# A change to a kernel

A Trainium2 kernel in raw Bass. Each change is traced through the code before it is run; then its result is given, and at the end why.

## The inputs

From the reference program:

~~~python
D_MODEL = 1024
BATCH = 1
SEQ = 512
DEPTH = 2
PLE_DIM = 256
HEAD_DIM = 64
SB_WIDTH = D_MODEL // 4
SB_HEADS = SB_WIDTH // HEAD_DIM
MLA_WIDTH = D_MODEL // 2
MLA_HEADS = MLA_WIDTH // HEAD_DIM
MLA_NOPE_DIM = 64
MLA_ROPE_DIM = 32
MLA_V_DIM = HEAD_DIM
MLA_Q_RANK = 384
MLA_KV_RANK = 256
CONV_WIDTH = D_MODEL // 4
CONV_K = 3
MIX_WIDTH = SB_WIDTH + MLA_WIDTH + CONV_WIDTH
IN_SIZES = (SB_WIDTH, SB_WIDTH, SB_WIDTH,
            MLA_Q_RANK, MLA_KV_RANK, MLA_ROPE_DIM,
            CONV_WIDTH, CONV_WIDTH, CONV_WIDTH)
IN_WIDTH = sum(IN_SIZES)
D_FF = 2816
Q_BLOCK = 128
ROPE_BASE = 10000.0
EPS = 1e-6
NEG_INF = -1e30
DEPTH_2 = 1
POOL_WINDOWS = (2, 4, 8, 16)
POOL_GROUPS = len(POOL_WINDOWS)
POOL_WIDTH = D_MODEL // 2
POOL_GROUP_DIM = POOL_WIDTH // POOL_GROUPS
RNN_WIDTH = D_MODEL
RNN_HEADS = 16
RNN_HEAD_DIM = RNN_WIDTH // RNN_HEADS
RNN_CONV = 4
LRU_C = 8.0
D_FF_2 = 3 * D_MODEL
FFN_CONV = 3
N_BRANCH = 2
RMS_EPS = 1e-6
IN_POOL = POOL_WIDTH
def setup_inputs(seed=0):
    out = dict(first_inputs(seed))
    for name, value in second_inputs(seed + 1).items():
        if name != "x":
            out[name + "_2"] = value
    return out
def setup_inputs(seed=0):
    import zlib
    import numpy as np
    out = dict(_drawn_inputs(seed))
    spreads = {}
    factors = {'g_mla_q': 7.43,
     'g_mla_kv': 4.621,
     'g_ffn2_post': 2.736,
     'g_ple_pre': 3.691,
     'g_mix_post_2': 2.882,
     'pool_scale_2': 3.359,
     'b_rg_gates_2': 50.554,
     'g_ffn_post_2': 3.14,
     'ffn_conv_b_2': 8.0,
     'g_ple_gate_2': 8.0,
     'g_ple_post_2': 6.029,
     'conv_b_2': 3.296}
    for name, (base, spread) in spreads.items():
        noise = np.random.default_rng([zlib.crc32(name.encode()), seed]).standard_normal(out[name].shape)
        drawn = base * np.exp(spread * noise) if base else spread * noise
        out[name] = __import__('jax').numpy.asarray(drawn.astype(out[name].dtype))
    for name, factor in factors.items():
        out[name] = (out[name] * factor).astype(out[name].dtype)
    return out
~~~

## The kernel

This version passes the check below. Parts that the changes do not touch are left out, as marked.

~~~python
from contextlib import ExitStack
import numpy as np
import concourse.bass as bass
from concourse import mybir
F32 = mybir.dt.float32
F32R = mybir.dt.float32r
I32 = mybir.dt.int32
ACT = mybir.ActivationFunctionType
ALU = mybir.AluOpType
AXX = mybir.AxisListType.X
P = 128
T = 512
TC = T // P
D = 1024
DC = D // P
LAYERS = 2
# ... lines 17 to 25 left out
ROPE = 32
QK = HD + ROPE
# ... lines 28 to 35 left out
HALF = T // 2
# ... lines 37 to 39 left out
    def done(self, *events):
        self.count += self.step
        for event in events:
            assert self.table.get(event, self.count) == self.count, event
            self.table[event] = self.count
        return self.handle, self.step
    def at(self, *event):
        return self.handle, self.table[event] if self.counted else 1
# ... lines 48 to 64 left out
STAGES = ("ffn", "mix", "ffn", "ple") * LAYERS + ("mix2", "ffn", "ple")
LAST = len(STAGES) - 1
# ... lines 67 to 70 left out
        self.a, self.units, self.place = a, [], {}
        for s, kind in enumerate(STAGES):
# ... lines 73 to 84 left out
        source = self.a[name][layer, first:first + k * P, col:col + width]
        return source.rearrange("(k p) n -> p k n", p=P), (k, width)
    def heads(self, name, layer, first, width, lo, hi):
        source = self.a[name][layer, first:first + P, :].rearrange("p (h c) -> p h c", c=width)
# ... lines 89 to 91 left out
        gate, up, down, width, shift = (
            ("w_up_2", "w_up_2", "w_down_2", FF2, FF2) if s > 8 else
            ("w1_gate", "w1_up", "w1_down", FF, 0) if s % 4 == 0 else ("w2_gate", "w2_up", "w2_down", FF, 0))
# ... lines 95 to 117 left out
        def gate(c):
            for kp in range(4):
                self.add((s, "gate", c, kp), self.rows("w_ple_gate" + tail, l, 2 * kp * P, 2, c * 512, 512))
        for part in ((lambda: gate(0), proj, lambda: gate(1)) if s == LAST else (proj, lambda: gate(0), lambda: gate(1))):
# ... lines 122 to 138 left out
        tile, before, last, ring = [], [], {}, 0
# ... lines 140 to 148 left out
def build_program(nc, a, consts_dram, out):
    with ExitStack() as ctx:
# ... lines 151 to 158 left out
        def at(name, shape, dt, offset):
            return nc.alloc_sbuf_tensor_at(name, shape, dt, offset=int(offset))
# ... lines 161 to 165 left out
        X = sb("X", [P, DC, T])
        HH = sb("HH", [P, DC, T], F32R)
        HL = sb("HL", [P, DC, T], F32R)
# ... lines 169 to 172 left out
        R = sb("R", [P, T])
        RP = sb("RP", [P, T])
        G = [sb(f"G{i}", [P, T]) for i in range(2)]
        U = [sb(f"U{i}", [P, T]) for i in range(2)]
# ... lines 177 to 186 left out
        ones = consts[:, P:2 * P]
# ... lines 188 to 191 left out
        inv_count = consts[:, 8 * P + 1:8 * P + 17]
        inv = consts[:, 8 * P:8 * P + 1]
# ... lines 194 to 201 stand in the diff
        HIDL = hid_tile("HIDL", [P, 24, T], 48, F32R)
        Y = hid_tile("Y", [P, DC, T], 0)
# ... lines 204 to 228 left out
        rows32 = slice(HD, HD + ROPE)
        PTOK = hid_tile("PTOK", [P, TC, PLE], 44)
        PTL = hid_tile("PTL", [P, 2, T], 44, F32R)
# ... lines 232 to 237 stand in the diff
            WL.append(hid_tile(f"WL{NSPLIT + i}", [P, UNIT], kb + 4, F32R))
        LX = hid_tile("LX", [P, DC, T], 0)
# ... lines 240 to 253 left out
        ps = [ctx.enter_context(nc.psum_tensor(f"ps{i}", [P, T], F32)) for i in range(8)]
# ... lines 255 to 257 left out
        pe = sem("s_tensor")
        act = sem("s_scalar")
        vec = sem("s_vector")
# ... lines 261 to 270 left out
        W = Weights(a)
        tile_of, before_in_tile = W.tiles()
        first_units = [W.first(s) for s in range(len(STAGES))]
# ... lines 274 to 280 left out
        for part in second_rows:
# ... lines 282 to 289 left out
        def pre_gain(s, n):
            if s > 7:
                return gain(("g_mix_pre", "g_ffn_pre", "g_ple_gate")[s - 8], s, n)
            return gain(("g_ffn1_pre", "g_mix_pre", "g_ffn2_pre", "g_ple_pre")[s % 4], s, n)
        def post_gain(s, n):
            if s > 7:
                return gain(("g_mix_post", "g_ffn_post", "g_ple_post")[s - 8], s, n)
            return gain(("g_ffn1_post", "g_mix_post", "g_ffn2_post", "g_ple_post")[s % 4], s, n)
        def col2(name, n):
            return par[:, cs[name] + n:cs[name] + n + 1]
        def groups(s):
# ... lines 301 to 329 stand in the diff
                e.wait_ge(*pe.at("unit", W[s - 1, "down", (11, 5, 9, 13)[tile_of[u] - NSPLIT]]))
            elif s and STAGES[s - 1] == "mix":
                e.wait_ge(*pe.at("unit", W[s - 1, "out", 0]))
            elif before_in_tile[u] is not None:
                e.wait_ge(*pe.at("unit", before_in_tile[u]))
        def split_high(e, u):
            n = W.size(u)
            e.wait_ge(*landed[u % NRAW].at(u))
            tiles_free(e, u)
            e.activation(WH[tile_of[u]][:, 0:n], raw[u % NRAW][:, 0:n], ACT.Copy).then_inc(*high.done((u,)))
        def split_low(e, u):
            n = W.size(u)
            e.wait_ge(*high.at(u))
            e.tensor_tensor(WL[tile_of[u]][:, 0:n], raw[u % NRAW][:, 0:n], WH[tile_of[u]][:, 0:n].bitcast(F32),
                            ALU.subtract).then_inc(*low.done((u,)))
# ... lines 345 to 428 left out
        def tensor_start(e):
            e.wait_ge(*identity_in.at("identity"))
            for h in range(2):
# ... lines 432 to 438 stand in the diff
                                           ident)
                    if n % 2:
                        last.then_inc(*pe.done(("x_turned", h, n // 2)))
                if h == 0:
# ... lines 443 to 465 stand in the diff
                e.wait_ge(*low.at(u))
                for i, bank in enumerate(banks):
                    for wait in free[i] if kp == 0 else ():
                        e.wait_ge(*wait)
                    for j in range(2):
                        kc = 2 * kp + j
                        if i == 0:
                            e.wait_ge(*vec.at("h_low", s, 1, kc))
# ... lines 474 to 481 left out
        def tensor_first_group(e, s, name, cols, free, between=None):
            units = first_units[s]
            for h in range(2):
                for kp, u in enumerate(units):
# ... lines 486 to 488 left out
                    for i in range(4):
# ... lines 490 to 492 left out
                        for j in range(2):
                            kc = 2 * kp + j
                            if i == 0:
                                e.wait_ge(*vec.at("h_low", s, h, kc))
# ... lines 497 to 502 left out
                        if s and h == 0 and kp == 1 and i == 1:
# ... lines 504 to 522 stand in the diff
                for wait in ready(k):
# ... lines 524 to 549 left out
        def tensor_last_rows(e, s, units, operand, ready, free):
# ... lines 551 to 553 left out
            for h in range(2):
                order = ([(k, b) for k in held for b in range(4)] + [(k, b) for b in range(4, DC) for k in held]
                         if h == 0 else [(k, b) for b in range(DC) for k in held])
                for k, b in order:
                    u = units[k]
                    if h == 0 and b == 0:
                        e.wait_ge(*low.at(u))
# ... lines 561 to 567 stand in the diff
                                wide_l[:, part(h)], False, k == nk - 1, h == 1)
# ... lines 569 to 575 left out
        def tensor_ffn(e, s):
            n_groups = groups(s)
            def cols(i, j):
                first = (i % 2) * 512 + j * 256 + (i // 2) * P
# ... lines 580 to 596 left out
        def tensor_embeddings(e, s, c, first_bank, free):
            u = W[s, "proj", c]
            e.wait_ge(*low.at(u))
            e.wait_ge(*vec.at("tokens_low", s, 1))
            for i in range(4):
                b = first_bank + i
                for wait in free[i]:
                    e.wait_ge(*wait)
                for j in range(2):
                    w = wide(i, j)
                    last = trio(e, ps[b][:], high_of(u)[:, w], low_of(u)[:, w], PTH[:, j, :], PTL[:, j, :],
                                j == 0, j == 1)
                last.then_inc(*pe.done(*[("embedding", s, 4 * c + i)] + ([("unit", u)] if i == 3 else [])))
                if c == 0 and i == 1 and s < LAST:
# ... lines 611 to 621 stand in the diff
            for h in range(2):
                for i in range(4):
                    b = 4 + i
                    if h:
                        e.wait_ge(*vec.at("gated", s, 0, b))
                    else:
                        e.wait_ge(*(act.at("x_scale", s) if b == 7 else act.at("embedding", s, b)))
# ... lines 629 to 641 left out
        def tensor_last(e, s):
            tensor_first_group(e, s, "gate", wide, rows_free(s - 1), lambda: tensor_tokens(e, s, 5, PTOK2))
            tensor_embeddings(e, s, 0, 4, [[act.at("y_scale", s - 1, 1)], [vec.at("tokens_low", s, 0)],
                                           [vec.at("tokens_low", s, 1)], [act.at("x_scale", s)]])
            tensor_embeddings(e, s, 1, 0, [[vec.at("gated", s, b)] for b in range(4)])
            for i in range(4):
                b = 4 + i
                e.wait_ge(*act.at("embedding", s, i))
                for kp in range(4):
# ... lines 651 to 653 left out
                    for j in range(2):
                        kc = 2 * kp + j
                        w = wide(i, j)
                        last = trio(e, ps[b][:], high_of(u)[:, w], low_of(u)[:, w], HH[:, kc, :], HL[:, kc, :],
                                    kc == 0, kc == DC - 1)
                    events = ([("gate", s, b)] if kp == 3 else []) + ([("unit", u)] if i == 3 else [])
# ... lines 660 to 666 stand in the diff
        def tensor_mix(e, s):
            def in_group(no, cols, banks, free, after=None):
                tensor_group(e, s, f"in{no}", [W[s, "in", no, kp] for kp in range(4)], cols, banks, free, after)
            def narrow(i, j):
                return slice(j * 256 + i * P, j * 256 + i * P + P)
            def with_rope(i, j):
                first = j * 512 + (i * P if i < 3 else 320)
# ... lines 674 to 821 left out
        def tensor_mix2(e, s):
# ... lines 823 to 842 left out
            def pair(n):
                return lambda: [gates(n), gates(n + 1)]
# ... lines 845 to 863 left out
        def tensor_store(e):
            for half in range(2):
                for t in range(TC):
# ... lines 867 to 872 left out
                    last.then_inc(*pe.done(("out", half, t)))
        def ln_exp_table(e):
            e.preload_act_table_set("natural_log_exp_and_others")
        def inverse_root(e, dst, source, width, *event):
# ... lines 877 to 947 stand in the diff
                {"ffn": scalar_ffn, "mix": scalar_mix, "mix2": scalar_mix2, "ple": scalar_last if s == LAST else scalar_ple}[kind](e, s)
            for t in range(TC):
                e.wait_ge(*pe.at("out", 0, t))
                e.activation(otok[:, t, 0:512], ps[t][:], ACT.Copy).then_inc(*act.done(("out", 0, t)))
        def scalar_start(e):
            copies = []
            first = 0
            for name, k in layer_rows:
                source = a[name] if len(a[name].shape) == 3 else a[name].rearrange("l (a n) -> l a n", a=1)
                copies.append((ptile[first:first + k, 0:LAYERS, :], source.rearrange("l a (r p) -> (a r) l p", p=P)))
                first += k
            for i, part_rows in enumerate(second_rows):
                first = 0
                for name, k in part_rows:
                    source = a[name][0]
                    source = (source.rearrange("(a r p) -> (a r) p", a=1, p=P) if len(source.shape) == 1
                              else source.rearrange("a (r p) -> (a r) p", p=P))
                    copies.append((ptile[first:first + k, LAYERS + i, :], source))
                    first += k
            for n, (target, source) in enumerate(copies):
                last = n == len(copies) - 1
                e.dma_start(target, source).then_inc(*params_in.done(("params",) if last else ("param", n)))
# ... lines 970 to 987 stand in the diff
                e.activation(table[:], table[:], ACT.Sin).then_inc(*act.done((name,)))
            e.wait_ge(*consts_in.at("consts"))
            for i, c0 in enumerate((0, 5 * P, 6 * P)):
                e.activation(masks[:, i, :], consts[:, c0:c0 + P], ACT.Copy).then_inc(*act.done(("masks", i)))
# ... lines 992 to 1024 left out
        def scalar_sigmoid(e, s, n, columns, event):
            e.wait_ge(*vec.at("gated", *event[1:]))
            e.activation(Y[:, n, columns], Y[:, n, columns], ACT.Sigmoid).then_inc(*act.done(event))
        def scalar_ple(e, s):
# ... lines 1029 to 1034 left out
            for n in range(4):
                scalar_sigmoid(e, s, n, slice(0, T), ("gate", s, n))
            split_high(e, rest[2])
            split_high(e, rest[3])
# ... lines 1039 to 1054 stand in the diff
            scalar_tokens(e, s, 5)
            scalar_x_scale(e, s)
            for kp in range(2):
                split_high(e, W[s, "gate", 1, kp])
            for c in range(2):
                for n in range(4 * c, 4 * c + 4):
                    e.wait_ge(*pe.at("embedding", s, n))
                    e.activation(E[:, n, :], ps[(4 + n) % 8][:], ACT.Copy).then_inc(*act.done(("embedding", s, n)))
# ... lines 1063 to 1070 left out
        def scalar_mix(e, s):
# ... lines 1072 to 1105 left out
            for b in range(2):
                e.wait_ge(*pe.at("q_nope", s, b))
                for q in range(2):
                    e.activation(QM[0:HD, 2 * b + q, :], ps[b][q * HD:(q + 1) * HD, :], ACT.Copy,
                                 scale=QK ** -0.5).then_inc(*act.done(("q_nope", s, b) if q else ("q_nope", s, b, 0)))
# ... lines 1111 to 1253 left out
        def stt(e, o, in0, scalar, in1, op0, op1):
            return e.scalar_tensor_tensor(out=o, in0=in0, scalar=scalar, in1=in1, op0=op0, op1=op1)
# ... lines 1256 to 1262 left out
        def vector_start(e):
            e.memset(eps[:], EPS)
            e.memset(tiny[:], 1e-37)
# ... lines 1266 to 1272 stand in the diff
            for i, w in enumerate(widths):
                e.wait_ge(*pe.at("params", i))
                e.tensor_copy(par[:, first:first + w], ps[i][:, 0:w]).then_inc(*vec.done(("param", i)))
                first += w
            e.wait_ge(*vec.at("param", len(widths) - 1))
            for l in range(LAYERS):
                for name in ("g_ffn1_post", "g_ffn2_post"):
                    c = l * widths[0] + cp[name]
# ... lines 1281 to 1301 stand in the diff
            e.wait_ge(*consts_in.at("consts"))
            e.wait_ge(*vec.at("angle", 0))
            e.tensor_scalar(ang[:], ang[:], inv, None, ALU.mult).then_inc(*vec.done(("angle",)))
            for name, t, quarter in (("sin", sinT, 0.0), ("cos", cosT, 0.25)):
                e.wait_ge(*(vec.at("angle") if name == "sin" else vec.at("sin")))
                e.tensor_scalar(turns[:], ang[:], 1.0 / TWO_PI, quarter, ALU.mult, ALU.add).then_inc(*vec.done((name, 0)))
                e.wait_ge(*vec.at(name, 0))
                e.tensor_scalar(turns[:], turns[:], MAGIC, MAGIC, ALU.add, ALU.subtract).then_inc(*vec.done((name, 1)))
                e.wait_ge(*vec.at(name, 1))
                stt(e, t[:], turns[:], -C1, ang[:], ALU.mult, ALU.add).then_inc(*vec.done((name, 2)))
                for i, c in enumerate((-C2, -C3)):
                    e.wait_ge(*vec.at(name, 2 + i))
                    stt(e, t[:], turns[:], c, t[:], ALU.mult, ALU.add).then_inc(*vec.done((name, 3 + i)))
                e.wait_ge(*vec.at(name, 4))
# ... lines 1316 to 1365 stand in the diff
                e.tensor_tensor(PTL[:, c, :], ps[bank + c][:], PTH[:, c, :].bitcast(F32), ALU.subtract
                                ).then_inc(*vec.done(("tokens_low", s, c)))
        def scaled(e, o, bank, s, *event):
            return e.tensor_tensor(o, ps[bank][:], R[:], ALU.mult).then_inc(*vec.done(event))
# ... lines 1370 to 1424 left out
        def vector_gate(e, s, n, columns, *event):
            e.wait_ge(*pe.at("gate", *event))
            e.tensor_tensor(Y[:, n, columns], ps[n][:, columns], R[:, columns], ALU.mult).then_inc(*vec.done(
                ("gated", *event)))
        def vector_gated(e, s, n, columns, gate, *events):
            e.wait_ge(*act.at("gate", *gate))
            e.tensor_tensor(Y[:, n, columns], Y[:, n, columns], E[:, n, columns], ALU.mult).then_inc(*vec.done(*events))
        def vector_ple(e, s):
# ... lines 1433 to 1437 left out
            e.wait_ge(*act.at("x_scale", s))
            for n in range(4):
                vector_gate(e, s, n, slice(0, T), s, n)
            split_low(e, rest[2])
# ... lines 1442 to 1455 stand in the diff
            vector_tokens(e, s, 5)
            split_low(e, W[s, "gate", 1, 0])
            e.wait_ge(*act.at("x_scale", s))
            for n in range(4):
# ... lines 1460 to 1468 stand in the diff
            for n in range(DC):
                if n >= 4:
                    vector_gate(e, s, n, slice(0, T), s, n)
                vector_gated(e, s, n, slice(0, T), (s, n), ("y", s, n))
                e.wait_ge(*vec.at("y", s, n))
                e.tensor_tensor(X[:, n, :], X[:, n, :], Y[:, n, :], ALU.add).then_inc(*vec.done(("x_out", n)))
        def vector_mix(e, s):
# ... lines 1476 to 1506 left out
            for c in range(5):
                g, scale = ((gain("g_mla_q", s, c), RP) if c < 3 else (gain("g_mla_kv", s, c - 3), U[1]))
# ... lines 1509 to 1609 left out
            def turned(n):
                hd, i, b = n // TC, n % TC, n % 2
                e.wait_ge(*pe.at("turned", s, n))
                if hd > 1:
                    e.wait_ge(*pe.at("lat_values", s, hd - 2))
                e.tensor_copy(PT[hd % 2][:, 0:i + 1, i * P:(i + 1) * P],
                              ps[2 + b][:, 0:(i + 1) * P].rearrange("p (j c) -> p j c", j=i + 1)
                              ).then_inc(*vec.done(("turned", s, n)))
# ... lines 1618 to 1640 left out
        def vector_mix2(e, s):
# ... lines 1642 to 1776 left out
            fetch(3)
# ... lines 1778 to 1809 stand in the diff
            e.wait_ge(*act.at("latent_square", s, 2))
            e.wait_ge(*pool.at("q_pair", s))
            e.tensor_tensor(CS[:, 0, :], CS[:, 0, :], CS[:, 2, :], ALU.add).then_inc(*pool.done(("q_squares", s)))
            e.wait_ge(*act.at("latent_square", s, 4))
            e.tensor_tensor(CS[:, 3, :], CS[:, 3, :], CS[:, 4, :], ALU.add).then_inc(*pool.done(("kv_squares", s)))
            for m in range(ROUNDS):
                j, b = key_tile(m), m % 2
                if 0 < j < TC - 1:
                    rest = slice((j + 1) * P, T)
                    e.wait_ge(*vec.at("sb_running", s, m))
                    e.wait_ge(*pe.at("sb_sum", s, m - 1))
                    if m > 1 and 0 < key_tile(m - 1) < TC - 1:
                        e.wait_ge(*pool.at("sb_running", s, m - 1))
                    e.tensor_tensor(SS[b][:, rest], SS[1 - b][:, rest], SP[b][:, rest], ALU.add
                                    ).then_inc(*pool.done(("sb_running", s, m)))
# ... lines 1825 to 1882 left out
    half = ROPE // 2
# ... lines 1884 to 1906 left out
~~~

## The check

Each version is built for the chip and then run in the instruction-level simulator with its race detector on. The run must end, and the outputs must be finite and agree with the reference within bounds. A version can fail by a data race, a semaphore race, a deadlock, NaN or inf, wrong values, a read of memory that it has not written, or a refusal by the build. The simulator fills memory that was never written with NaN and refuses most reads of bytes that still belong to an earlier tile.

## Change 1, to the kernel above

~~~diff
--- before.py
+++ after.py
@@ -194,8 +194,6 @@
         identr, mask_sb, mask_mla = masks[:, 0, :], masks[:, 1, :], masks[:, 2, :]
         cosT = at("cosT", [P, T], F32, rope_at)
         sinT = at("sinT", [P, T], F32, rope_at + 2 * KB)
-        SQ = [G[i // 2][:, i % 2 * HALF:(i % 2 + 1) * HALF] for i in range(4)]
-        ACC = {"y": U[0], "x": U[1]}
         def hid_tile(name, shape, kb, dt=F32):
             return at(name, shape, dt, hid_at + kb * KB)
         HIDH = hid_tile("HIDH", [P, 24, T], 0, F32R)
@@ -232,6 +230,10 @@
         PTH = hid_tile("PTH", [P, 2, T], 92, F32R)
         PTOK2 = hid_tile("PTOK2", [P, TC, PLE], 76)
         E = hid_tile("E", [P, DC, T], 28)
+        SQY = [hid_tile(f"SQY{i}", [P, HALF], 24 + i) for i in range(2)]
+        SQX = [U[1], hid_tile("SQX", [P, T], 26)]
+        TOTAL_Y = [U[0][:, h * HALF:(h + 1) * HALF] for h in range(2)]
+        TOTAL_X = [G[0], G[1]]
         ES = hid_tile("ES", [P, DC, T], 76)
         for i, kb in enumerate((16, 52, 60, 68)):
             WH.append(hid_tile(f"WH{NSPLIT + i}", [P, UNIT], kb, F32R))
@@ -301,29 +303,21 @@
             return (FF2 if s > 8 else FF) // 256
         def part(h):
             return slice(h * HALF, (h + 1) * HALF)
-        def turn_steps(s):
-            if STAGES[s] == "ple":
-                return (("g", 4), ("y", 4), ("x", 0), ("x", 1), ("g", 5), ("x", 2), ("y", 5), ("x", 3), ("g", 6),
-                        ("x", 4), ("y", 6), ("x", 5), ("g", 7), ("x", 6), ("y", 7), ("x", 7))
-            steps = [("y", 0), ("y", 1)]
-            for n in range(DC):
-                steps += [("y", n + 2)] * (n + 2 < DC) + [("x", n)]
-            return steps
-        def square_order(s):
-            order = []
-            if s and STAGES[s - 1] == "ple":
-                order += [("y", s - 1, h, n) for h in range(2) for n in range(4)]
-                order += [("y", s - 1, 0, n) for n in range(4, DC)]
-            elif s:
-                order += [("y", s - 1, 0, n) for n in range(DC)]
-            if s:
-                order += [("x", s, 0, n) if kind == "x" else ("y", s - 1, 1, n)
-                          for kind, n in turn_steps(s - 1) if kind != "g"]
-            else:
-                order += [("x", 0, 0, n) for n in range(DC)]
-            return order + [("x", s, 1, n) for n in range(DC)]
-        squares = [q for s in range(len(STAGES)) for q in square_order(s)]
-        square_place = {q: i for i, q in enumerate(squares)}
+        def pair(tile, m, h):
+            return tile[:, 2 * m:2 * m + 2, part(h)]
+        def two(tile):
+            return tile[:].rearrange("p (c t) -> p c t", c=2)
+        def y_squares():
+            for s in range(LAST):
+                if STAGES[s] == "ple":
+                    order = [(h, n) for first in (0, 4) for h in range(2) for n in range(first, first + 4)]
+                else:
+                    order = [(h, n) for h in range(2) for n in range(DC)]
+                yield from ((s, h, n) for h, n in order if n)
+        y_order = list(y_squares())
+        y_place = {q: i for i, q in enumerate(y_order)}
+        def y_at(s, h, n):
+            return (vec if STAGES[s] == "ple" else act).at("y", s, h, n)
         def tiles_free(e, u):
             s = next((s for s in range(1, len(STAGES)) if u in first_units[s]), None)
             if s and STAGES[s - 1] == "ffn":
@@ -432,7 +426,7 @@
                 e.wait_ge(*x_in[h].at("x", 2 * h + 1))
                 for n in range(DC):
                     if h and n % 2 == 0:
-                        e.wait_ge(*vec.at("x", 0, 0, n + 1))
+                        e.wait_ge(*vec.at("x", 0, 0, n // 2))
                     for t in range(2):
                         first = n % 2 * HALF + t * P
                         last = e.transpose(ps[4 + n // 2][:, first:first + P], xtok[:, 2 * h + t, n * P:(n + 1) * P],
@@ -443,23 +437,24 @@
                     e.wait_ge(*params_in.at("params"))
                     for i, w in enumerate(widths):
                         e.transpose(ps[i][:, 0:w], ptile[0:w, i, :], ident[0:w, 0:w]).then_inc(*pe.done(("params", i)))
-        def tensor_squares(e, q, o, h=None):
-            kind, s = q
-            columns = slice(0, T) if h is None else part(h)
-            for half in (0, 1) if h is None else (h,):
-                e.wait_ge(*pool.at("sum", kind, s, half, DC - 1))
-            e.matmul(o, ones, ACC[kind][:, columns], start=True, stop=True).then_inc(*pe.done(
-                ("squares", q) if h is None else ("squares", q, h)))
+        def tensor_x_squares(e, s, h):
+            e.wait_ge(*vec.at("x_sum", s, h))
+            e.matmul(ps[7][:, part(h)], ones, TOTAL_X[h][:, part(0)], start=True, stop=True).then_inc(*pe.done(
+                ("x_squares", s, h)))
+        def tensor_y_squares(e, s, h, bank):
+            e.wait_ge(*vec.at("y_sum", s, h, DC - 1))
+            e.matmul(ps[bank][:, part(0)], ones, TOTAL_Y[h], start=True, stop=True).then_inc(*pe.done(
+                ("y_squares", s, h)))
         def tensor_first_squares(e, s):
             if STAGES[s] == "ple":
                 for b in range(4):
                     e.wait_ge(*vec.at("gated", s, b))
             else:
-                e.wait_ge(*vec.at("y", s, 1, 0))
-            tensor_squares(e, ("y", s), ps[0][:, part(0)], 0)
+                e.wait_ge(*y_at(s, 1, 0))
+            tensor_y_squares(e, s, 0, 0)
         def tensor_second_squares(e, s, bank):
-            e.wait_ge(*vec.at("gated" if STAGES[s] == "ple" else "y", s, 1, bank))
-            tensor_squares(e, ("y", s), ps[bank][:, part(0)], 1)
+            e.wait_ge(*(vec.at("gated", s, 1, bank) if STAGES[s] == "ple" else y_at(s, 1, bank)))
+            tensor_y_squares(e, s, 1, bank)
         def tensor_group(e, s, name, units, cols, banks, free, after=None):
             for kp, u in enumerate(units):
                 wh, wl = high_of(u), low_of(u)
@@ -504,19 +499,19 @@
                             tensor_second_squares(e, s - 1, 4)
                     if h and kp == 2:
                         e.wait_ge(*act.at("x_scale", s, 0))
-                        tensor_squares(e, ("x", s), ps[7][:, part(1)], 1)
+                        tensor_x_squares(e, s, 1)
                 if h == 0:
-                    if s:
-                        e.wait_ge(*vec.at("gated" if STAGES[s - 1] == "ple" else "y", s - 1, 1, 7))
+                    if s == 0:
+                        e.wait_ge(*vec.at("x", 0, 1, 3))
                     else:
-                        e.wait_ge(*vec.at("x", 0, 1, 7))
-                    tensor_squares(e, ("x", s), ps[7][:, part(0)], 0)
+                        e.wait_ge(*(vec.at("gated", s - 1, 1, 7) if STAGES[s - 1] == "ple" else y_at(s - 1, 1, 7)))
+                    tensor_x_squares(e, s, 0)
                     if between:
                         between()
         def rows_free(s):
             if STAGES[s] == "ple":
                 return [[act.at("y_scale", s, 0)]] + [[vec.at("gated", s, b)] for b in range(1, 4)]
-            return [[act.at("y_scale", s, 0)]] + [[vec.at("y", s, 1, b)] for b in range(1, 4)]
+            return [[act.at("y_scale", s, 0)]] + [[y_at(s, 1, b)] for b in range(1, 4)]
         def tensor_first_rows(e, units, operand, ready, free):
             for k, u in enumerate(units[:-NSPLIT]):
                 e.wait_ge(*low.at(u))
@@ -561,7 +556,7 @@
                         for wait in ready(k):
                             e.wait_ge(*wait)
                     if h and k == held[0]:
-                        e.wait_ge(*vec.at("y", s, 0, b))
+                        e.wait_ge(*y_at(s, 0, b))
                     c = slice(b * P, (b + 1) * P)
                     wide_h, wide_l = operand(k)
                     last = trio(e, ps[b][:, part(h)], high_of(u)[:, c], low_of(u)[:, c], wide_h[:, part(h)],
@@ -611,11 +606,12 @@
                     tensor_second_squares(e, s - 1, 7)
         def tensor_ple(e, s):
             tensor_embeddings(e, s, 0, 0, rows_free(s - 1))
-            tensor_embeddings(e, s, 1, 4, [[vec.at("y", s - 1, 1, b)] for b in range(4, 7)] +
+            tensor_embeddings(e, s, 1, 4, [[y_at(s - 1, 1, b)] for b in range(4, 7)] +
                               [[act.at("y_scale", s - 1, 1)]])
             def both_squares():
                 e.wait_ge(*act.at("embedding", s, 7))
-                tensor_squares(e, ("x", s), ps[7][:])
+                for h in range(2):
+                    tensor_x_squares(e, s, h)
             tensor_group(e, s, "gate", [W[s, "gate", 0, kp] for kp in range(4)], wide, range(4),
                          [[act.at("embedding", s, b)] for b in range(4)], {2: both_squares})
             units = [W[s, "gate", 1, kp] for kp in range(4)]
@@ -660,7 +656,7 @@
                     if events:
                         last.then_inc(*pe.done(*events))
                 if i == 1:
-                    e.wait_ge(*pool.at("embedding_sum"))
+                    e.wait_ge(*vec.at("embedding_sum", DC - 1))
                     e.wait_ge(*act.at("embedding", s, 4))
                     e.matmul(ps[0][:], ones, ES[:, 0, :], start=True, stop=True).then_inc(*pe.done(
                         ("embedding_squares",)))
@@ -877,71 +873,72 @@
             e.activation(dst, source, ACT.Ln, bias=eps[:, 0:1], scale=1.0 / width).then_inc(*act.done((*event, "ln")))
             e.wait_ge(*act.at(*event, "ln"))
             e.activation(dst, dst, ACT.Exp, scale=-0.5).then_inc(*act.done(event))
-        def scalar_square(e, kind, s, h, n, source):
-            i = square_place[kind, s, h, n]
-            if i >= 4:
-                k_, s_, h_, n_ = squares[i - 4]
-                e.wait_ge(*pool.at("sum", k_, s_, h_, max(1, n_)))
-            e.activation(SQ[i % 4], source, ACT.Square).then_inc(*act.done(("square", kind, s, h, n)))
         def scalar_x_scale(e, s):
-            if STAGES[s] == "ple" and s < LAST:
-                e.wait_ge(*pe.at("squares", ("x", s)))
-                inverse_root(e, R[:], ps[7][:], D, "x_scale", s)
-                return
             for h in range(2):
-                e.wait_ge(*pe.at("squares", ("x", s), h))
+                e.wait_ge(*pe.at("x_squares", s, 1 if STAGES[s] == "ple" and s < LAST else h))
                 inverse_root(e, R[:, part(h)], ps[7][:, part(h)], D, *(("x_scale", s) if h else ("x_scale", s, 0)))
         def scalar_y_scale(e, s, h, bank):
-            e.wait_ge(*pe.at("squares", ("y", s), h))
+            e.wait_ge(*pe.at("y_squares", s, h))
             inverse_root(e, RP[:, part(h)], ps[bank][:, part(0)], D, "y_scale", s, h)
+        def scalar_y_square(e, s, h, n, source):
+            target = TOTAL_Y[h]
+            if n:
+                i = y_place[s, h, n]
+                target = SQY[i % 2][:]
+                if i >= 2:
+                    e.wait_ge(*vec.at("y_sum", *y_order[i - 2]))
+            e.activation(target, source, ACT.Square).then_inc(*act.done(("y_square", s, h, n)))
+        def scalar_products(e, s, h, n):
+            e.wait_ge(*pe.at("y", s, h, n))
+            scalar_y_square(e, s, h, n, ps[n][:, part(h)])
+            e.activation(Y[:, n, part(h)], ps[n][:, part(h)], ACT.Copy, scale=post_gain(s, n)).then_inc(*act.done(
+                ("y", s, h, n)))
+        def scalar_input(e, s, h, m):
+            e.wait_ge(*vec.at("x", s, h, m))
+            for n in (2 * m, 2 * m + 1):
+                e.activation(HH[:, n, part(h)], X[:, n, part(h)], ACT.Copy, scale=pre_gain(s, n)).then_inc(*act.done(
+                    ("h_high", s, h, n)))
+            if m >= 2:
+                if m == 3 or h == 1:
+                    e.wait_ge(*vec.at("x_pairs", s, h, m - 2) if m == 3 else vec.at("x_pairs", s, 0, 2))
+            elif m == 1 and h:
+                e.wait_ge(*vec.at("x_pairs", s, 0, 3))
+            e.activation(two(TOTAL_X[h] if m == 0 else SQX[m % 2]), pair(X, m, h), ACT.Square).then_inc(*act.done(
+                ("x_square", s, h, m)))
         def scalar_end(e, s):
             ln_exp_table(e)
             for u in first_units[s + 1]:
                 split_high(e, u)
             for n in range(DC):
-                e.wait_ge(*pe.at("y", s, 0, n))
-                scalar_square(e, "y", s, 0, n, ps[n][:, part(0)])
-            scalar_turn(e, s)
-        def scalar_high(e, s, h, n):
-            e.wait_ge(*vec.at("x", s, h, n))
-            e.activation(HH[:, n, part(h)], X[:, n, part(h)], ACT.Copy, scale=pre_gain(s, n)).then_inc(*act.done(
-                ("h_high", s, h, n)))
-        def scalar_input(e, s, h, n):
-            scalar_high(e, s, h, n)
-            scalar_square(e, "x", s, h, n, X[:, n, part(h)])
-        def scalar_turn(e, s):
-            to_ple = STAGES[s + 1] == "ple" and s + 1 < LAST
-            def embedding(b):
-                e.wait_ge(*pe.at("embedding", s + 1, b))
-                e.activation(E[:, b, :], ps[b][:], ACT.Copy).then_inc(*act.done(("embedding", s + 1, b)))
-            for kind, n in turn_steps(s):
-                if kind == "g":
-                    scalar_sigmoid(e, s, n, part(1), ("gate", s, 1, n))
-                elif kind == "y" and STAGES[s] == "ple":
-                    e.wait_ge(*vec.at("y", s, 1, n))
-                    scalar_square(e, "y", s, 1, n, Y[:, n, part(1)])
-                elif kind == "y":
-                    e.wait_ge(*pe.at("y", s, 1, n))
-                    scalar_square(e, "y", s, 1, n, ps[n][:, part(1)])
-                else:
-                    if n == 0:
-                        if STAGES[s] == "ple":
-                            ln_exp_table(e)
-                        scalar_y_scale(e, s, 0, 0)
-                    scalar_input(e, s + 1, 0, n)
-            if to_ple:
-                embedding(0)
-                embedding(1)
-            if STAGES[s] == "ple":
-                ln_exp_table(e)
-            scalar_y_scale(e, s, 1, 7 if to_ple else 4)
-            if to_ple:
-                embedding(2)
-                embedding(3)
-            for n in range(DC):
-                scalar_input(e, s + 1, 1, n)
-                if to_ple and n < 4:
-                    embedding(4 + n)
+                scalar_products(e, s, 0, n)
+            scalar_products(e, s, 1, 0)
+            scalar_products(e, s, 1, 1)
+            scalar_y_scale(e, s, 0, 0)
+            scalar_products(e, s, 1, 2)
+            scalar_input(e, s + 1, 0, 0)
+            scalar_products(e, s, 1, 3)
+            scalar_products(e, s, 1, 4)
+            scalar_input(e, s + 1, 0, 1)
+            for n in (5, 6, 7):
+                scalar_products(e, s, 1, n)
+            scalar_input(e, s + 1, 0, 2)
+            scalar_input(e, s + 1, 0, 3)
+            if STAGES[s + 1] == "ple" and s + 1 < LAST:
+                scalar_embeddings(e, s + 1, 0, 1)
+                scalar_y_scale(e, s, 1, 7)
+                scalar_embeddings(e, s + 1, 2, 3)
+                for m in range(4):
+                    scalar_input(e, s + 1, 1, m)
+                    if m < 2:
+                        scalar_embeddings(e, s + 1, 4 + 2 * m, 5 + 2 * m)
+            else:
+                scalar_y_scale(e, s, 1, 4)
+                for m in range(4):
+                    scalar_input(e, s + 1, 1, m)
+        def scalar_embeddings(e, s, *banks):
+            for b in banks:
+                e.wait_ge(*pe.at("embedding", s, b))
+                e.activation(E[:, b, :], ps[b][:], ACT.Copy).then_inc(*act.done(("embedding", s, b)))
         def scalar_program(e):
             scalar_start(e)
             for s, kind in enumerate(STAGES):
@@ -970,18 +967,10 @@
             ln_exp_table(e)
             units = first_units[0]
             e.wait_ge(*vec.at("params"))
-            split_high(e, units[0])
-            for n in range(4):
-                scalar_input(e, 0, 0, n)
-            split_high(e, units[1])
-            for n in range(4, DC):
-                scalar_input(e, 0, 0, n)
-            split_high(e, units[2])
-            for n in range(4):
-                scalar_input(e, 0, 1, n)
-            split_high(e, units[3])
-            for n in range(4, DC):
-                scalar_input(e, 0, 1, n)
+            for i, u in enumerate(units):
+                split_high(e, u)
+                for m in (i % 2 * 2, i % 2 * 2 + 1):
+                    scalar_input(e, 0, i // 2, m)
         def scalar_tables(e):
             for name, table in (("sin", sinT), ("cos", cosT)):
                 e.wait_ge(*vec.at(name))
@@ -1039,16 +1028,34 @@
             for h in range(2):
                 for n in range(4):
                     e.wait_ge(*vec.at("y", s, h, n))
-                    scalar_square(e, "y", s, h, n, Y[:, n, part(h)])
+                    scalar_y_square(e, s, h, n, Y[:, n, part(h)])
             for u in first_units[s + 1]:
                 split_high(e, u)
-            for n in range(4, DC + 1):
-                if n < DC:
-                    scalar_sigmoid(e, s, n, part(0), ("gate", s, 0, n))
-                if n > 4:
-                    e.wait_ge(*vec.at("y", s, 0, n - 1))
-                    scalar_square(e, "y", s, 0, n - 1, Y[:, n - 1, part(0)])
-            scalar_turn(e, s)
+            def gate(h, n):
+                scalar_sigmoid(e, s, n, part(h), ("gate", s, h, n))
+            def square(h, n):
+                e.wait_ge(*vec.at("y", s, h, n))
+                scalar_y_square(e, s, h, n, Y[:, n, part(h)])
+            gate(0, 4)
+            for n in range(5, DC):
+                gate(0, n)
+                square(0, n - 1)
+            square(0, 7)
+            gate(1, 4)
+            square(1, 4)
+            ln_exp_table(e)
+            scalar_y_scale(e, s, 0, 0)
+            for m in range(3):
+                scalar_input(e, s + 1, 0, m)
+                if m:
+                    square(1, 4 + m)
+                gate(1, 5 + m)
+            scalar_input(e, s + 1, 0, 3)
+            square(1, 7)
+            ln_exp_table(e)
+            scalar_y_scale(e, s, 1, 4)
+            for m in range(4):
+                scalar_input(e, s + 1, 1, m)
         def scalar_last(e, s):
             for c in range(2):
                 split_high(e, W[s, "proj", c])
@@ -1266,7 +1273,7 @@
             def turned(h, m):
                 e.wait_ge(*pe.at("x_turned", h, m))
                 e.tensor_copy(X[:, 2 * m:2 * m + 2, part(h)], ps[4 + m][:].rearrange("p (c t) -> p c t", c=2)
-                              ).then_inc(*vec.done(("x", 0, h, 2 * m), ("x", 0, h, 2 * m + 1)))
+                              ).then_inc(*vec.done(("x", 0, h, m)))
             for m in range(4):
                 turned(0, m)
             first = 0
@@ -1281,21 +1288,15 @@
                     last = e.tensor_scalar(par[:, c:c + 8], par[:, c:c + 8], 0.5, None, ALU.mult)
             last.then_inc(*vec.done(("params",)))
             e.wait_ge(*vec.at("params"))
-            units = first_units[0]
-            split_low(e, units[0])
-            for n in range(4):
-                vector_low(e, 0, 0, n)
-            split_low(e, units[1])
-            for n in range(4, DC):
-                vector_low(e, 0, 0, n)
-            for m in range(4):
-                turned(1, m)
-            split_low(e, units[2])
-            for n in range(4):
-                vector_low(e, 0, 1, n)
-            split_low(e, units[3])
-            for n in range(4, DC):
-                vector_low(e, 0, 1, n)
+            for i, u in enumerate(first_units[0]):
+                h = i // 2
+                if i == 2:
+                    for m in range(4):
+                        turned(1, m)
+                split_low(e, u)
+                for m in (i % 2 * 2, i % 2 * 2 + 1):
+                    vector_low(e, 0, h, m)
+                    vector_x_sum(e, 0, h, m)
         def vector_tables(e):
             e.wait_ge(*pos_in.at("positions"))
             e.tensor_copy(ang[:], posi[:]).then_inc(*vec.done(("angle", 0)))
@@ -1316,50 +1317,65 @@
                 e.tensor_scalar(t[:], t[:], quarter * TWO_PI, 3.1415925, ALU.add, ALU.min).then_inc(*vec.done((name, 5)))
                 e.wait_ge(*vec.at(name, 5))
                 e.tensor_scalar(t[:], t[:], -3.1415925, None, ALU.max).then_inc(*vec.done((name,)))
-        def vector_low(e, s, h, n):
-            e.wait_ge(*act.at("h_high", s, h, n))
-            stt(e, HL[:, n, part(h)], X[:, n, part(h)], pre_gain(s, n), HH[:, n, part(h)].bitcast(F32), ALU.mult,
-                ALU.subtract).then_inc(*vec.done(("h_low", s, h, n)))
-        def vector_update(e, s, h, n):
-            if n == 0:
+        def vector_low(e, s, h, m):
+            for n in (2 * m, 2 * m + 1):
+                e.wait_ge(*act.at("h_high", s, h, n))
+                stt(e, HL[:, n, part(h)], X[:, n, part(h)], pre_gain(s, n), HH[:, n, part(h)].bitcast(F32), ALU.mult,
+                    ALU.subtract).then_inc(*vec.done(("h_low", s, h, n)))
+        def vector_x_sum(e, s, h, m):
+            total = TOTAL_X[h]
+            e.wait_ge(*act.at("x_square", s, h, m))
+            if m:
+                if m > 1:
+                    e.wait_ge(*vec.at("x_pairs", s, h, m - 1))
+                e.tensor_tensor(total[:], total[:], SQX[m % 2][:], ALU.add).then_inc(*vec.done(("x_pairs", s, h, m)))
+            if m == 3:
+                e.wait_ge(*vec.at("x_pairs", s, h, 3))
+                e.tensor_tensor(total[:, part(0)], total[:, part(0)], total[:, part(1)], ALU.add).then_inc(*vec.done(
+                    ("x_sum", s, h)))
+        def vector_y_sum(e, s, h, n):
+            e.wait_ge(*act.at("y_square", s, h, n))
+            if n > 1:
+                e.wait_ge(*vec.at("y_sum", s, h, n - 1))
+            e.tensor_tensor(TOTAL_Y[h], TOTAL_Y[h], SQY[y_place[s, h, n] % 2][:], ALU.add).then_inc(*vec.done(
+                ("y_sum", s, h, n)))
+        def vector_update(e, s, h, m):
+            if m == 0:
                 e.wait_ge(*act.at("y_scale", s, h))
-            y = Y[:, n, part(h)]
             if STAGES[s] == "ple":
-                e.wait_ge(*vec.at("y", s, h, n))
-                scaled_y = stt(e, y, y, post_gain(s, n), RP[:, part(h)], ALU.mult, ALU.mult)
+                for n in (2 * m, 2 * m + 1):
+                    e.wait_ge(*vec.at("y", s, h, n))
+                    y = Y[:, n, part(h)]
+                    last = stt(e, y, y, post_gain(s, n), RP[:, part(h)], ALU.mult, ALU.mult)
             else:
-                e.wait_ge(*vec.at("y", s, h, n))
-                scaled_y = e.tensor_tensor(y, y, RP[:, part(h)], ALU.mult)
-            scaled_y.then_inc(*vec.done(("y_scaled", s, h, n)))
-            if n >= 2:
-                vector_low(e, s + 1, h, n - 2)
-            e.wait_ge(*vec.at("y_scaled", s, h, n))
-            e.tensor_tensor(X[:, n, part(h)], X[:, n, part(h)], y, ALU.add).then_inc(*vec.done(("x", s + 1, h, n)))
-            if n == DC - 1:
-                vector_low(e, s + 1, h, n - 1)
-                vector_low(e, s + 1, h, n)
-        def vector_products(e, s, h, n):
-            e.wait_ge(*act.at("square", "y", s, h, n))
-            e.tensor_scalar(Y[:, n, part(h)], ps[n][:, part(h)], post_gain(s, n), None, ALU.mult
-                            ).then_inc(*vec.done(("y", s, h, n)))
+                e.wait_ge(*act.at("y", s, h, 2 * m + 1))
+                last = e.tensor_tensor(pair(Y, m, h), pair(Y, m, h),
+                                       RP[:, part(h)].unsqueeze(1).to_broadcast([P, 2, HALF]), ALU.mult)
+            last.then_inc(*vec.done(("y_scaled", s, h, m)))
+            if m:
+                vector_low(e, s + 1, h, m - 1)
+            e.wait_ge(*vec.at("y_scaled", s, h, m))
+            e.tensor_tensor(pair(X, m, h), pair(X, m, h), pair(Y, m, h), ALU.add).then_inc(*vec.done(("x", s + 1, h, m)))
+            if m:
+                vector_x_sum(e, s + 1, h, m - 1)
+        def vector_updated(e, s, h):
+            vector_low(e, s + 1, h, 3)
+            vector_x_sum(e, s + 1, h, 3)
         def vector_end(e, s):
             for u in first_units[s + 1]:
                 split_low(e, u)
-            for n in range(DC):
-                vector_products(e, s, 0, n)
-            vector_turn(e, s)
-        def vector_turn(e, s):
-            for kind, n in turn_steps(s):
-                if kind == "g":
-                    vector_gate(e, s, n, part(1), s, 1, n)
-                elif kind == "y" and STAGES[s] == "ple":
-                    vector_gated(e, s, n, part(1), (s, 1, n), ("y", s, 1, n))
-                elif kind == "y":
-                    vector_products(e, s, 1, n)
-                else:
-                    vector_update(e, s, 0, n)
-            for n in range(DC):
-                vector_update(e, s, 1, n)
+            for n in range(1, DC):
+                vector_y_sum(e, s, 0, n)
+            vector_y_sum(e, s, 1, 1)
+            for m in range(4):
+                vector_update(e, s, 0, m)
+                if m < 3:
+                    vector_y_sum(e, s, 1, 2 * m + 2)
+                    vector_y_sum(e, s, 1, 2 * m + 3)
+            vector_updated(e, s, 0)
+            for m in range(4):
+                vector_update(e, s, 1, m)
+            vector_updated(e, s, 1)
         def vector_tokens(e, s, bank):
             for c in range(2):
                 e.wait_ge(*act.at("tokens_high", s, c))
@@ -1442,14 +1458,39 @@
             for n in range(4):
                 vector_gated(e, s, n, slice(0, T), (s, n), ("y", s, 0, n), ("y", s, 1, n))
             split_low(e, rest[3])
+            for h in range(2):
+                for n in range(1, 4):
+                    vector_y_sum(e, s, h, n)
             for u in first_units[s + 1]:
                 split_low(e, u)
-            for n in range(4, DC + 1):
-                if n < DC:
-                    vector_gate(e, s, n, part(0), s, 0, n)
-                if n > 4:
-                    vector_gated(e, s, n - 1, part(0), (s, 0, n - 1), ("y", s, 0, n - 1))
-            vector_turn(e, s)
+            def gate(h, n):
+                vector_gate(e, s, n, part(h), s, h, n)
+            def gated(h, n):
+                vector_gated(e, s, n, part(h), (s, h, n), ("y", s, h, n))
+            gate(0, 4)
+            for n in range(5, DC):
+                gate(0, n)
+                gated(0, n - 1)
+                if n > 5:
+                    vector_y_sum(e, s, 0, n - 2)
+            gated(0, 7)
+            vector_y_sum(e, s, 0, 6)
+            vector_y_sum(e, s, 0, 7)
+            gate(1, 4)
+            gated(1, 4)
+            for m in range(3):
+                vector_update(e, s, 0, m)
+                if m:
+                    gated(1, 4 + m)
+                gate(1, 5 + m)
+                vector_y_sum(e, s, 1, 4 + m)
+            gated(1, 7)
+            vector_update(e, s, 0, 3)
+            vector_y_sum(e, s, 1, 7)
+            vector_updated(e, s, 0)
+            for m in range(4):
+                vector_update(e, s, 1, m)
+            vector_updated(e, s, 1)
         def vector_last(e, s):
             for c in range(2):
                 split_low(e, W[s, "proj", c])
@@ -1460,9 +1501,14 @@
                 vector_gate(e, s, n, slice(0, T), s, n)
             for kp in range(1, 4):
                 split_low(e, W[s, "gate", 1, kp])
+            e.wait_ge(*act.at("embedding_square", 0))
+            for n in range(1, DC):
+                e.wait_ge(*act.at("embedding_square", n))
+                if n > 1:
+                    e.wait_ge(*vec.at("embedding_sum", n - 1))
+                e.tensor_tensor(ES[:, 0, :], ES[:, 0, :], ES[:, n, :], ALU.add).then_inc(*vec.done(("embedding_sum", n)))
             e.wait_ge(*act.at("embedding_scale"))
             for n in range(DC):
-                e.wait_ge(*act.at("embedding_square", n))
                 last = stt(e, E[:, n, :], E[:, n, :], post_gain(s, n), U[1][:], ALU.mult, ALU.mult)
             last.then_inc(*vec.done(("embedding_scaled",)))
             e.wait_ge(*vec.at("embedding_scaled"))
@@ -1778,32 +1824,14 @@
             fetch(4)
             assert not ahead
             vector_end(e, s)
-        def gpsimd_sum(e, kind, s, h, n):
-            if n == 0:
-                return
-            e.wait_ge(*act.at("square", kind, s, h, n))
-            total = ACC[kind][:, part(h)]
-            if n > 1:
-                e.wait_ge(*pool.at("sum", kind, s, h, n - 1))
-            e.tensor_tensor(total, SQ[square_place[kind, s, h, 0] % 4] if n == 1 else total,
-                            SQ[square_place[kind, s, h, n] % 4], ALU.add).then_inc(*pool.done(("sum", kind, s, h, n)))
         def gpsimd_program(e):
             for s, kind in enumerate(STAGES):
+                if kind == "mix":
+                    gpsimd_mix(e, s)
                 if kind == "mix2":
                     e.wait_ge(*pe.at("embedding", s - 1, 7))
                     e.memset(bd[:], 0.0).then_inc(*pool.done(("bd_zero",)))
-                for q in square_order(s):
-                    gpsimd_sum(e, *q)
-                if kind == "mix":
-                    gpsimd_mix(e, s)
-                if kind == "mix2":
                     gpsimd_mix2(e, s)
-            for n in range(1, DC):
-                e.wait_ge(*act.at("embedding_square", n))
-                if n > 1:
-                    e.wait_ge(*pool.at("embedding_sum", n - 1))
-                e.tensor_tensor(ES[:, 0, :], ES[:, 0, :], ES[:, n, :], ALU.add).then_inc(*pool.done(
-                    ("embedding_sum",) if n == DC - 1 else ("embedding_sum", n)))
         def gpsimd_mix(e, s):
             e.wait_ge(*act.at("latent_square", s, 1))
             e.tensor_tensor(CS[:, 0, :], CS[:, 0, :], CS[:, 1, :], ALU.add).then_inc(*pool.done(("q_pair", s)))
~~~

### Trace

1. Hunks in order.
- Tiles: `SQ` and `ACC` go. New: `SQY` (hid 24 and 25 KiB, 1 KiB each), `SQX` (`U[1]`, hid 26 to 28), `TOTAL_Y` (halves of `U[0]`), `TOTAL_X` (`G[0]`, `G[1]`).
- Helpers: `pair`, `two`, `y_order`, `y_place`, `y_at` replace the square order.
- Tensor start: event `("x",0,0,n//2)`.
- Squares matmuls: x into ps[7], y into ps[0] and ps[4] or ps[7].
- First group, `rows_free`, last rows, ple: waits through `y_at`. Last stage: `vec` `embedding_sum`.
- Scalar: products (square and scaled copy), pair squares, new interleavings.
- Vector: pair updates, sums, embedding sums.
- Pool: sums removed.

2. Space. `Y` holds 8*512*4 = 16 KiB, hid 0 to 16. The first extra WH/WL pair is at 16 to 24 and `E` at 28 to 44. `SQY` and `SQX` end exactly at 28, so they overlap none of these. They do alias `HIDH` chunks 12 and 13 (2 KiB per chunk). Is PE still reading those in an ffn? `scalar_products` first waits `pe.at("y", s, h, n)`. The rows still to be read for h=1 are only the held ones, the last `NSPLIT` of 22 or 24. `tiles_free` relies on down units 11, 5, 9, 13 finishing early, which matches a short held tail. PE matmuls complete in program order by the Trainium skill's TensorE page, so chunks 12 and 13 are finished. The mix tiles of lines 204 to 228 are left out, so their use of 24 to 28 cannot be checked.

3. `y_order` against the issue order. For ffn and mix: (0,1..7), (1,1..7), and `scalar_end` issues exactly that. For ple: (0,1..3), (1,1..3), (0,4..7), (1,4..7). `scalar_ple` squares h=0 then h=1 for n<4, then (0,4) to (0,7), (1,4), (1,5), (1,6), (1,7). These match. n=0 goes to `TOTAL_Y[h]` and takes no slot. Each slot waits on the `y_sum` two places earlier, which is the previous reader of the same slot.

4. Can the slot waits deadlock in `scalar_end`?
- (1,1) waits sum (0,6), (1,2) waits (0,7), (1,3) waits (1,1). Vector does all of these before `vector_update(0,0)`.
- `scalar_y_scale(0)` precedes (1,2) and needs PE's squares, which wait `y_at(s,1,0)` and sum (0,7). Both are issued already.
- (1,4) waits (1,2), which vector reaches after update 0. Update 0 needs only the y scale.
- Input 1 needs x 1. Update 1 first needs `h_high` 0,1 and ends with `x_square` 0, both from input 0.
- (1,5), (1,6), (1,7) wait (1,3), (1,4), (1,5). The last two sums follow update 1 on vector, which does not depend on products 5 to 7 before them.
- Input 2 waits x 2. Update 2 needs input 1 only. Input 3 waits `x_pairs` (0,1), produced in update 2.
No cycle. PE's second squares need sum (1,7), after update 2. At that point PE has consumed only the h_low chunks of kp 0 and 1, so it holds nobody up.

5. The ple interleaving.
- (0,6) waits sum (0,4), which vector issues at n=6 after `gated(0,5)`. `gated(0,5)` needs sigmoid (0,5), issued earlier. (0,7) waits (0,5), at n=7.
- Vector's gate (1,4) follows sum (0,7), whose square the scalar queue issues before its own gate (1,4).
- m=0: update, gate(1,5), sum (1,4); scalar: input, gate (1,5). m=1: vector's gated (1,5) needs that sigmoid; scalar square (1,5) waits sum (0,7). m=2: square (1,6) waits sum (1,4), already done.
- Last: square (1,7) waits sum (1,5), while vector's update (0,3) needs only input 2.
The order closes without a cycle.

6. `SQX` reuse. m=1 uses hid 26, m=2 uses `U[1]`, m=3 uses hid 26. h=0, m=3 waits pairs (0,1). h=1, m=1 waits pairs (0,3). h=1, m=2 waits (0,2). h=1, m=3 waits (1,1). For h=0, m=1 and m=2 have no wait here. Is the previous reader ordered? The previous sums led to `x_sum`, then PE `x_squares`, which the scalar queue waited on before `x_scale`. Ffn readers of `U[1]` feed the hidden rows, and the y matmul waits cover them.

7. `TOTAL_X` = `G`. The m=0 square writes [P,2,256] into 512 columns, and pairs m=1 to 3 add. The fold adds columns 256 to 511 onto 0 to 255 after a wait on pairs 3, and PE reads `part(0)`. All 8 chunks are counted once. In ffn, `G` is rewritten only with data that needs `R`. `R` follows `x_squares` (s,1), the last read of `G[1]`.

8. PSUM banks. PE's h=1 write to bank b waits `y_at(s,0,b)`. This is the scalar copy that follows the square in the same queue, so both reads are finished. Bank 0 squares wait `y_at(s,1,0)`, bank 4 waits (1,4), bank 7 waits (1,7). Vector no longer reads those banks outside ple. Ple's `both_squares` writes both halves of bank 7 after `embedding` 7. Does the second `start=True` harm the first half? The Trainium skill's PSUM page says that only the written-bits are cleared, not data. Scalar waits for `x_squares` h=1 before reading either half, so there is no collision.

9. Y and X. The scalar copy writes `Y`; update waits `act.at("y", s, h, 2*m+1)`, which covers both chunks. In ple only the second of two scalings increments, and the add waits for it. Vector is a strict FIFO by the skill's PSUM page, so the first is complete too. The in-place scaling of ple's `Y` follows `y_scale`, which follows every square's read. Operands are [P,2,256] SBUF tensors starting at partition 0, legal on both engines.

10. Start. Scalar input (0,0,m) waits `vec.at("x",0,h,m)`, published per pair. PE's transpose of bank 4+n//2 waits the same pair. Vector turns h=1 before `split_low` of unit 2, and nothing in h=0 needs that unit earlier. PE waits x(0,1,3) before bank 7.

11. Last stage. Vector sums squares 0 to 7 before `embedding_scale`; PE waits sum 7 after i=1. The low weights and gates 0 to 3 that PE needs precede the sums on vector. Scalar lines 1063 to 1070 are left out, but gates for n>=4 already followed `embedding_scale` on vector, so squares cannot depend on them. E is scaled only after all squares have read it.

12. Pool. The removed sums carried waits on squares. What remains starts with `latent_square` in mix and `embedding` 7 for `bd`, each its own wait. The interior of `gpsimd_mix2` is left out.

13. Weighing. No printed line yields a fault. The riskiest new access is the scalar write into hid 24 to 28 over live `HIDH` rows, closed by the `pe.at("y", s, h, n)` wait. The remaining doubt is the unseen mix tiles and Pool's earlier start. A pass is expected.

Verdict before the run: it passes the check (chance of passing: 84 in 100).

### Result

The version passed the check. It also gave the right result on a Trainium2 chip.

## Why change 1 passed

A near version failed with a data race:

~~~text
PsumBankConflict: PSUM bank conflict (core 0): Activation READ(ps7) and the earlier PE WRITE(ps7) both use PSUM bank 7, partitions 0-31, and nothing orders them: the earlier instruction is PE instruction #4929 and engine Activation is only synchronized with PE instructions through #4928.
Prior Instruction I-16918 :  PE Matmult wait:S[s_vector]>=635 out=[dt.float32@ps7_set+256:[[512, 128], [1, 256]]] in=[dt.float32@G1_65_set:[[512, 128], [1, 256]], dt.float32@consts_68_set+128:[[1041, 128], [1, 128]]] start_tensor_calc=True stop_tensor_calc=True tile_size=(128, 128) tile_position=(0, 0)  update:S[s_tensor]++1
[cut]
~~~

From that version to this one:

~~~diff
--- before.py
+++ after.py
@@ -876,5 +876,5 @@
         def scalar_x_scale(e, s):
             for h in range(2):
-                e.wait_ge(*pe.at("x_squares", s, h))
+                e.wait_ge(*pe.at("x_squares", s, 1 if STAGES[s] == "ple" and s < LAST else h))
                 inverse_root(e, R[:, part(h)], ps[7][:, part(h)], D, *(("x_scale", s) if h else ("x_scale", s, 0)))
         def scalar_y_scale(e, s, h, bank):
@@ -1459,9 +1459,9 @@
                 vector_gated(e, s, n, slice(0, T), (s, n), ("y", s, 0, n), ("y", s, 1, n))
             split_low(e, rest[3])
-            for u in first_units[s + 1]:
-                split_low(e, u)
             for h in range(2):
                 for n in range(1, 4):
                     vector_y_sum(e, s, h, n)
+            for u in first_units[s + 1]:
+                split_low(e, u)
             def gate(h, n):
                 vector_gate(e, s, n, part(h), s, h, n)
~~~

The place that could most easily break is bank 7 in the `tensor_ple` stages. `both_squares` issues `tensor_x_squares` for h=0 and h=1 back to back, into `ps[7][:, part(0)]` and `ps[7][:, part(1)]`, with no wait on the scalar engine between them. If the scalar engine waited only for the h=0 event, its read of the first half could meet the second write. Different columns do not help: the Trainium skill's PSUM page makes the unit of collision bank × 32-partition quadrant.

The passing line `e.wait_ge(*pe.at("x_squares", s, 1 if STAGES[s] == "ple" and s < LAST else h))` holds the read of either half until the second matmul is complete. Elsewhere, PE itself waits `act.at("x_scale", s, 0)` before the h=1 matmul, so waiting for `h` suffices.

The near version waited for `h` everywhere. Its message names the pair: an Activation READ of ps7, and PE Matmult #4929 writing `ps7_set+256` from `G1_65_set`, which is `TOTAL_X[1]`, so the h=1 matmul. The scalar engine was synchronized only through #4928, likely the h=0 matmul. The rule comes from the message and that skill page; the missing order comes from the code. That the near version harms a chip was not run.

The trace in hindsight. The forecast was right. Step 8 decided it: the wait for h=1 "before reading either half" is the line that the near version lacked.

Step 8 also says "Vector no longer reads those banks outside ple". False: `vector_start` reads `ps[4 + m]`, banks 4 to 7, and `ps[i]`.

Step 5 starts at (0,6) and skips the first six slot squares: scalar issues them before its `split_high` loop, and square (0,3) waits sum (0,1). The passing code keeps `vector_y_sum` for n 1 to 3 ahead of vector's `split_low` loop; the near version, as its diff shows, had the reverse order, which by the code is a cycle; its message reports only the race, so no run shows that cycle.

Steps 2, 6, 7, 11 and 12 rest partly on left-out lines, and step 9 infers completion from a FIFO queue. The pass settles their doubts for the simulator; the chip run gave right values.

To carry over. When one squares matmul is split into two that write halves of one PSUM bank, check that the reader of the first half waits for the second matmul, or that the second matmul waits for that reader.
